# A change to a kernel

A Trainium2 kernel in Tile. Each change is traced through the code before it is run; then its result is given, and at the end why.

## The inputs

From the reference program:

~~~python
D_MODEL = 1024
BATCH = 1
SEQ = 2048
DEPTH = 2
DEC_BATCH = 1
DEC_SEQ = 256
PAST_LEN = 128
PLE_DIM = 256
GRID_W = 64
HEAD_DIM = 64
QBLK = 128
EPS = 1e-6
ROPE_THETA = 10000.0
A_HEADS = 8
A_KV_HEADS = 2
A_GROUPS = A_HEADS // A_KV_HEADS
A_WIDTH = A_HEADS * HEAD_DIM
A_KV_WIDTH = A_KV_HEADS * HEAD_DIM
B_HEADS = 4
B_QK_WIDTH = B_HEADS * 2 * HEAD_DIM
B_V_DIM = 2 * HEAD_DIM
B_WIDTH = B_HEADS * B_V_DIM
AB_SPLITS = (A_WIDTH, A_KV_WIDTH, A_KV_WIDTH, A_WIDTH, B_QK_WIDTH, B_QK_WIDTH, B_WIDTH, B_WIDTH)
AB_OFFSETS = tuple(int(v) for v in np.cumsum(AB_SPLITS)[:-1])
AB_IN = int(sum(AB_SPLITS))
AB_OUT = A_WIDTH + B_WIDTH
ALIBI_SLOPES = tuple(2.0 ** (-8.0 * (h + 1) / B_HEADS) for h in range(B_HEADS))
C_WIDTH = D_MODEL
POOL_WINDOWS = (2, 4, 8, 16)
C_GROUPS = len(POOL_WINDOWS)
C_GRP = C_WIDTH // C_GROUPS
N_EVEN = (DEPTH + 1) // 2
N_ODD = DEPTH // 2
kernel_name = "hybrid_gqa_diffattn_pool_encoder"
F32 = jnp.float32
_drawn_inputs = setup_inputs
def setup_inputs(seed: int = 0) -> dict:
    key = jax.random.key(seed)
    ks = jax.random.split(key, 24)
    nrm = lambda k, shape, s: jax.random.normal(k, shape, F32) * s
    gain = lambda k, shape: 1.0 + 0.05 * jax.random.normal(k, shape, F32)
    return {
        "x_prompt": nrm(ks[0], (BATCH, SEQ, D_MODEL), 1.0),
        "x_sample": nrm(ks[1], (DEC_BATCH, DEC_SEQ, D_MODEL), 1.0),
        "p_prompt": nrm(ks[2], (DEPTH, BATCH, SEQ, PLE_DIM), 1.0),
        "p_sample": nrm(ks[3], (DEPTH, DEC_BATCH, DEC_SEQ, PLE_DIM), 1.0),
        "norm_mix": gain(ks[4], (DEPTH, D_MODEL)),
        "w_in_ab": nrm(ks[5], (N_EVEN, D_MODEL, AB_IN), D_MODEL ** -0.5),
        "qn_a": gain(ks[6], (N_EVEN, HEAD_DIM)),
        "kn_a": gain(ks[7], (N_EVEN, HEAD_DIM)),
        "qn_b": gain(ks[8], (N_EVEN, HEAD_DIM)),
        "kn_b": gain(ks[9], (N_EVEN, HEAD_DIM)),
        "lam_q1": nrm(ks[10], (N_EVEN, HEAD_DIM), 0.1),
        "lam_k1": nrm(ks[11], (N_EVEN, HEAD_DIM), 0.1),
        "lam_q2": nrm(ks[12], (N_EVEN, HEAD_DIM), 0.1),
        "lam_k2": nrm(ks[13], (N_EVEN, HEAD_DIM), 0.1),
        "subln_b": gain(ks[14], (N_EVEN, B_V_DIM)),
        "w_out_ab": nrm(ks[15], (N_EVEN, AB_OUT, D_MODEL), AB_OUT ** -0.5),
        "w_in_c": nrm(ks[16], (N_ODD, D_MODEL, 2 * C_WIDTH), D_MODEL ** -0.5),
        "w_grp_c": nrm(ks[17], (N_ODD, C_GROUPS, C_GRP, C_GRP), C_GRP ** -0.5),
        "scale_c": gain(ks[18], (N_ODD, C_WIDTH)),
        "w_out_c": nrm(ks[19], (N_ODD, C_WIDTH, D_MODEL), C_WIDTH ** -0.5),
        "norm_ple": gain(ks[20], (DEPTH, D_MODEL)),
        "w_ple_gate": nrm(ks[21], (DEPTH, D_MODEL, D_MODEL), D_MODEL ** -0.5),
        "w_ple_proj": nrm(ks[22], (DEPTH, PLE_DIM, D_MODEL), PLE_DIM ** -0.5),
    }
def setup_inputs(seed=0):
    import zlib
    import numpy as np
    out = dict(_drawn_inputs(seed))
    spreads = {}
    factors = {'qn_a': 8.0,
     'kn_a': 8.0,
     'qn_b': 3.65,
     'kn_b': 3.103,
     'lam_q1': 127.997,
     'subln_b': 3.887,
     'scale_c': 3.037,
     'norm_ple': 13.103,
     'lam_q2': 34.768,
     'lam_k2': 8.0}
    for name, (base, spread) in spreads.items():
        noise = np.random.default_rng([zlib.crc32(name.encode()), seed]).standard_normal(out[name].shape)
        drawn = base * np.exp(spread * noise) if base else spread * noise
        out[name] = __import__('jax').numpy.asarray(drawn.astype(out[name].dtype))
    for name, factor in factors.items():
        out[name] = (out[name] * factor).astype(out[name].dtype)
    return out
~~~

## The kernel

This version passes the check below. Parts that the changes do not touch are left out, as marked.

~~~python
import math
from contextlib import ExitStack
import numpy as np
import concourse.bass as bass
import concourse.tile as tile
from concourse import mybir
from concourse._compat import with_exitstack
from concourse.masks import make_identity
F32 = mybir.dt.float32
F32R = mybir.dt.float32r
F16 = mybir.dt.float16
AF = mybir.ActivationFunctionType
# ... lines 13 to 16 left out
P = 128
D = 1024
KC = D // P
S0, S1 = 2048, 256
T = S0 + S1
EPS = 1e-6
HD = 64
LAM_INIT = 0.8 - 0.6 * math.exp(-0.3 * 0)
SEQS = [(0, S0), (S0, S1)]
# ... lines 26 to 32 stand in the diff
    ve, ac, po, pe, sy = nc.vector, nc.scalar, nc.gpsimd, nc.tensor, nc.sync
    xin = [ins["x_prompt"][0], ins["x_sample"][0]]
    pin = [ins["p_prompt"][:, 0], ins["p_sample"][:, 0]]
    yout = [outs[0][0], outs[1][0]]
    def rows(pair, t0, n):
        return pair[0][t0 : t0 + n] if t0 < S0 else pair[1][t0 - S0 : t0 - S0 + n]
    const = ctx.enter_context(tc.tile_pool(name="const", bufs=1))
    small = ctx.enter_context(tc.tile_pool(name="small", bufs=4))
# ... lines 41 to 49 stand in the diff
        return psum.tile([P, 512], F32, tag="f", name="pf", bufs=1)
    def dscratch(name, shape):
        return dram.tile(shape, F32, name=name)
    xT_d = [dscratch(f"xT{i}_d", [D, T]) for i in "hl"]
    qT_d = [dscratch(f"qT{i}_d", [D, T]) for i in "hl"]
    kT_d = [dscratch(f"kT{i}_d", [512, T]) for i in "hl"]
    v_d = [dscratch(f"v{i}_d", [T, 512]) for i in "hl"]
    yT_d = [dscratch(f"yT{i}_d", [D, T]) for i in "hl"]
    ycT_d = [dscratch(f"ycT{i}_d", [D, T]) for i in "hl"]
    gT_d = dscratch("gT_d", [D, T])
    h_d = dscratch("h_d", [T, D])
    m_d = dscratch("m_d", [D, D])
    pp_d = [dscratch(f"pp{i}_d", [T, D]) for i in range(2)]
    ident = const.tile([P, P], F32, name="ident")
# ... lines 64 to 72 left out
    gmix = [chan_col(f"gmix{i}", ins["norm_mix"][i]) for i in range(2)]
    gple = [chan_col(f"gple{i}", ins["norm_ple"][i]) for i in range(2)]
# ... lines 75 to 77 left out
    ve.tensor_scalar(out=subg, in0=subg, scalar1=1.0 - LAM_INIT, scalar2=None, op0=ALU.mult)
    lam = const.tile([P, 1], F32, name="lam")
# ... lines 80 to 86 left out
        ve.tensor_tensor(out=lp, in0=la, in1=lb, op=ALU.mult)
        ve.tensor_reduce(out=lsum[:, i : i + 1], in_=lp, axis=AX.X, op=ALU.add)
# ... lines 89 to 91 left out
    ve.tensor_tensor(out=ldif, in0=lexp[:, 0:1], in1=lexp[:, 1:2], op=ALU.subtract)
    ve.tensor_scalar(out=ldif, in0=ldif, scalar1=LAM_INIT, scalar2=None, op0=ALU.add)
# ... lines 94 to 103 left out
        po.tensor_tensor(out=r, in0=r, in1=mhalf[:, :n], op=ALU.pow)
        return r
    def split_ps(ps, hi, lo):
        ac.copy(hi, ps)
        ve.tensor_tensor(out=lo, in0=ps, in1=hi.bitcast(F32), op=ALU.subtract)
    def split_po(src, hi, lo):
        po.tensor_scalar(out=hi, in0=src, scalar1=1.0, scalar2=1.0, op0=ALU.mult, op1=ALU.mult)
        po.tensor_tensor(out=lo, in0=src, in1=hi.bitcast(F32), op=ALU.subtract)
# ... lines 112 to 123 left out
    def load_w(pool, w, rows_, cols, tag, gain=None):
        width = sum(b - a for a, b in cols)
        got = []
        for c in range(rows_ // P):
            hi = pool.tile([P, width], F32R, tag=f"{tag}h{c}", name="whi", bufs=1)
            lo = pool.tile([P, width], F32R, tag=f"{tag}l{c}", name="wlo", bufs=1)
            o = 0
            for a, b in cols:
                for x in range(a, b, 512):
                    n = min(512, b - x)
                    load_slot(w[c * P : (c + 1) * P, x : x + n], hi[:, o : o + n], lo[:, o : o + n],
                              None if gain is None else gain[:, c : c + 1])
                    o += n
            got.append((hi, lo))
        return got
    def load2(pair, tiles, at_):
        for d, t in zip(pair, tiles):
            sy.dma_start(t.bitcast(F32), at_(d))
# ... lines 142 to 144 left out
    def mm3(out, lhs, rhs, first, last):
        pe.matmul(out, lhsT=lhs[0], rhs=rhs[0], start=first, stop=False)
        pe.matmul(out, lhsT=lhs[0], rhs=rhs[1], start=False, stop=False)
        pe.matmul(out, lhsT=lhs[1], rhs=rhs[0], start=False, stop=last)
    def norm_rows(pool, xt, nb=2):
        ss = small.tile([P, 1], F32, tag="ss", name="ss")
        xn = pool.tile([P, D], F32, tag="xn", name="xn", bufs=nb)
        ac.activation(xn, xt, AF.Square, accum_out=ss)
        r = rstd_of(ss, 1.0 / D, 1)
        po.tensor_scalar(out=xn, in0=xt, scalar1=r, scalar2=1.0, op0=ALU.mult, op1=ALU.mult)
        return xn
    def transpose_rows(xn, hi, lo, col):
        for half in range(2):
            pt = pt_()
            for j in range(4):
                c = half * 4 + j
                pe.transpose(pt[:, j * P : (j + 1) * P], xn[:, c * P : (c + 1) * P], ident)
# ... lines 162 to 173 stand in the diff
            xl = p1.tile([P, KC, NB], F32R, tag="xl", name="xl")
            for tt in range(NB // P):
                xt = p1.tile([P, D], F32, tag="xt", name="xt")
                sy.dma_start(xt, rows(xin, t0 + tt * P, P))
                transpose_rows(norm_rows(p1, xt, 1), xh, xl, tt * P)
# ... lines 179 to 185 stand in the diff
        sy.dma_start(sin_t, ins["rope_sin"].rearrange("(n p) d -> p n d", p=P))
        g_a = p1c.tile([P, 10, HD], F32, name="g_a")
        for n, a, b, f in (("qn_a", 0, 8, HD ** -0.5), ("kn_a", 8, 10, 1.0)):
            g = p1c.tile([P, HD], F32, name=f"g_{n}")
            sy.dma_start(g, ins[n][0].partition_broadcast(P))
            ve.tensor_scalar(out=g_a[:, a:b], in0=g.unsqueeze(1).broadcast_to([P, b - a, HD]),
                             scalar1=f, scalar2=None, op0=ALU.mult)
        for t0 in BLOCKS:
            xh, xl = nxt
            if t0 + NB < T:
                nxt = chain(t0 + NB)
            for tt in range(NB // P):
# ... lines 198 to 218 stand in the diff
                ve.tensor_tensor(out=qr.rearrange("p (h d) -> p h d", d=HD), in0=q3,
                                 in1=cos_t[:, pos].unsqueeze(1).broadcast_to([P, 10, HD]), op=ALU.mult)
                q4 = qn.rearrange("p (h i s d) -> p h i s d", i=2, s=2, d=16)
                t4 = tmp.rearrange("p (h i s d) -> p h i s d", i=2, s=2, d=16)
                s4 = sin_t[:, pos].rearrange("p (i s d) -> p i s d", i=2, s=2)
# ... lines 224 to 236 left out
                pt = pt_()
                for j in range(4):
                    pe.transpose(pt[:, j * P : (j + 1) * P], qr[:, j * P : (j + 1) * P], ident)
                qh = p1.tile([P, 4, P], F32R, tag="qh", name="qh")
                ql = p1.tile([P, 4, P], F32R, tag="ql", name="ql")
                split_ps(pt.rearrange("p (c t) -> p c t", t=P), qh, ql)
                store2(qT_d, (qh, ql), lambda d: d[0:512, tq : tq + P].rearrange("(c p) t -> p c t", p=P))
# ... lines 244 to 252 stand in the diff
                sy.dma_start(gT_d[m2 * 256 : m2 * 256 + 256, t0 : t0 + NB].rearrange("(m p) t -> p m t", p=P), gs)
    def load_q(row0, nh, t0, n):
        got = []
        for i, d in enumerate(qT_d):
            q = at.tile([P, 512], F32R, tag=f"q{i}", name="q")
            qv = q.rearrange("p (h t) -> p h t", t=n)
            for half in range(2):
                sy.dma_start(qv[half * 64 : half * 64 + 64].bitcast(F32),
# ... lines 261 to 271 stand in the diff
            for i, s in enumerate(tiles):
                pe.transpose(pt[:, (c * 2 + i) * P : (c * 2 + i + 1) * P], s[:, (c0 + c) * P : (c0 + c + 1) * P], ident)
        ph = at.tile([P, 2, 256], F32R, tag="ph", name="ph")
# ... lines 275 to 306 stand in the diff
            r0 = g * 256 + pair * P
            gt = at.tile([P, P], F32, tag="gt", name="gt")
# ... lines 309 to 320 stand in the diff
            yt = at.tile([P, P], F32, tag="yt", name="yt")
            ve.tensor_tensor(out=yt[0:64], in0=ov[0:64, 0:P], in1=ot[0:64], op=ALU.add)
            ve.tensor_tensor(out=yt[64:128], in0=ov[64:128, P : 2 * P], in1=ot[64:128], op=ALU.add)
            po.tensor_tensor(out=yt, in0=yt, in1=gt, op=ALU.mult)
            yh = at.tile([P, P], F32R, tag="yh", name="yh")
            yl = at.tile([P, P], F32R, tag="yl", name="yl")
# ... lines 327 to 344 stand in the diff
        for i, n in enumerate(("qn_b", "kn_b")):
            sy.dma_start(gk[:, i], ins[n][0].partition_broadcast(P))
        ve.tensor_copy(gains[:, 4:8], gk[:, 1].unsqueeze(1).broadcast_to([P, 4, HD]))
        for h2 in range(2):
            o = h2 * 256
            W = load_w(pbc, wab, D, [(a + o, a + o + 256) for a in (1280, 1792, 2304, 2816)], "w1", gmix[0])
# ... lines 351 to 354 left out
            for t0 in BLOCKS:
                xh = pb.tile([P, KC, NB], F32R, tag="xh", name="xh", bufs=1)
                xl = pb.tile([P, KC, NB], F32R, tag="xl", name="xl", bufs=1)
                load2(xT_d, (xh, xl), lambda d: d[:, t0 : t0 + NB].rearrange("(c p) t -> p c t", p=P))
                for tt in range(NB // P):
                    tq = t0 + tt * P
                    ts_ = slice(tt * P, (tt + 1) * P)
                    ps = pf_()
                    for c in range(KC):
                        mm3(ps, (xh[:, c, ts_], xl[:, c, ts_]), (W[c][0][:, 0:512], W[c][1][:, 0:512]), c == 0, c == KC - 1)
                    qn = pb.tile([P, 512], F32, tag="qn", name="qn")
                    q3 = qn.rearrange("p (h d) -> p h d", d=HD)
                    ac.copy(qn, ps)
                    sq = pb.tile([P, 512], F32, tag="sq", name="sq", bufs=1)
                    ac.activation(sq, qn, AF.Square)
                    ss = small.tile([P, 8], F32, tag="qss8", name="qss")
                    ve.tensor_reduce(out=ss, in_=sq.rearrange("p (h d) -> p h d", d=HD), axis=AX.X, op=ALU.add)
                    r = rstd_of(ss, 1.0 / HD, 8)
                    ve.tensor_tensor(out=q3, in0=q3, in1=r.unsqueeze(2).broadcast_to([P, 8, HD]), op=ALU.mult)
                    po.tensor_tensor(out=q3, in0=q3, in1=gains, op=ALU.mult)
                    yield 5.1
                    pv = pf_()
# ... lines 377 to 400 left out
                gs = pb.tile([P, 2, NB], F32, tag="gs", name="gs", bufs=1)
# ... lines 402 to 404 left out
    def att_b():
        dist = kvb.tile([P, 3968], F16, name="dist")
        po.iota(dist, pattern=[[-1, 3968]], base=1920, channel_multiplier=1, allow_small_or_imprecise_dtypes=True)
        ac.activation(dist, dist, AF.Abs)
        def first(h, t0, S, q0, km, q):
            slope = 4.0 ** -(h + 1)
            am = []
            s0s = small.tile([P, 2], F32, tag="s0s", name="s0s")
            for qi in range(2):
# ... lines 414 to 439 stand in the diff
            gt = at.tile([P, 256], F32, tag="gtb", name="gt")
# ... lines 441 to 451 stand in the diff
            ve.scalar_tensor_tensor(out=yg, in0=ov, scalar=subg, in1=gt, op0=ALU.mult, op1=ALU.mult)
            pst = pt_()
            for qi in range(2):
                pe.matmul(pst[:, qi : qi + 1], lhsT=sq[:, qi * P : (qi + 1) * P], rhs=ones[:, 0:1], start=True, stop=True)
            es = small.tile([P, 2], F32, tag="es", name="es")
            ve.scalar_tensor_tensor(out=es, in0=s0s, scalar=EPS, in1=s0s, op0=ALU.mult, op1=ALU.mult)
            r = rstd_of(pst[:, 0:2], 1.0 / P, 2, extra=es)
            dg = at.tile([P, 2, P], F32, tag="dg", name="dg", bufs=1)
            for qi in range(2):
                po.tensor_scalar(out=dg[:, qi], in0=ident, scalar1=r[:, qi : qi + 1], scalar2=1.0, op0=ALU.mult, op1=ALU.mult)
            pr = pt_()
            pe.matmul(pr[:, 0:256], lhsT=ones, rhs=dg.rearrange("p a b -> p (a b)"), start=True, stop=True)
            ve.tensor_tensor(out=yg, in0=yg, in1=pr[:, 0:256], op=ALU.mult)
            yh = at.tile([P, 256], F32R, tag="yhb", name="yh")
            yl = at.tile([P, 256], F32R, tag="ylb", name="yl")
            split_po(yg, yh, yl)
            store2(yT_d, (yh, yl), lambda d: d[512 + h * P : 640 + h * P, tq : tq + 256])
        prev = None
        for h in range(4):
            km = []
            for m in range(2):
                k = kvb.tile([P, T], F32R, tag="kk", name="kk", bufs=3)
                r0 = h * P + m * HD
# ... lines 475 to 532 stand in the diff
                ph = fw.tile([P, 4, P], F32R, tag="yh", name="ph")
# ... lines 534 to 540 stand in the diff
                            (W[c][0], W[c][1]), c == 0, c == 1)
                mo = fw.tile([P, D], F32, tag="xr", name="mo")
                ac.copy(mo[:, 0:512], ps)
# ... lines 544 to 626 stand in the diff
        ZW = NB + 24
        nxt = chain(0)
        for t0 in BLOCKS:
            first = t0 in (0, S0)
            last = t0 + NB in (S0, T)
            xh, xl = nxt
            if t0 + NB < T:
                nxt = chain(t0 + NB)
            for g in range(4):
                w = WINDOWS[g]
                pg, pz = po_(), pf_()
# ... lines 638 to 719 left out
def kernel(**inputs):
# ... lines 721 to 723 left out
    arrays, ins = {}, {}
    given = {n: inputs[n] for n in _INS}
    given["rope_cos"], given["rope_sin"], given["pool_edge"] = _tables()
    for name, v in given.items():
        a = np.ascontiguousarray(v)
        arrays[f"in_{name}_dram"] = a
# ... lines 730 to 736 stand in the diff
~~~

## The check

Each version is built for the chip and then run in the instruction-level simulator with its race detector on. The run must end, and the outputs must be finite and agree with the reference within bounds. A version can fail by a data race, a semaphore race, a deadlock, NaN or inf, wrong values, a read of memory that it has not written, or a refusal by the build. The simulator fills memory that was never written with NaN and refuses most reads of bytes that still belong to an earlier tile. Tile gives a tile its slot at its first write; tiles of one tag take their slots in the order in which the code first writes them, while other ready work may be reordered; a deadlock over slots is found when the kernel is built.

## Change 1, to the kernel above

~~~diff
--- before.py
+++ after.py
@@ -26,7 +26,8 @@
 NB = 256
 BLOCKS = list(range(0, S0 + S1, NB))
 WINDOWS = (2, 4, 8, 16)
-RATIO_A, RATIO_B = 0.56, 0.37
+RATIOS = 0.7, 0.7, 0.45
+LEAD, EARLY, LATE = 0.75, 0.5, 2
 @with_exitstack
 def trunk_kernel(ctx: ExitStack, tc: tile.TileContext, ins, outs):
     nc = tc.nc
@@ -41,9 +42,9 @@
     psum = ctx.enter_context(tc.tile_pool(name="psum", bufs=1, space=PSUM))
     dram = ctx.enter_context(tc.tile_pool(name="dram", bufs=1, space=DRAM))
     def pa():
-        return psum.tile([P, 1024], F32, tag="a", name="pa", bufs=2)
+        return psum.tile([P, 512], F32, tag="a", name="pa", bufs=3)
     def pt_():
-        return psum.tile([P, 512], F32, tag="t", name="pt", bufs=2)
+        return psum.tile([P, 512], F32, tag="t", name="pt", bufs=3)
     def po_():
         return psum.tile([P, 512], F32, tag="o", name="po", bufs=1)
     def pf_():
@@ -162,12 +163,12 @@
             cs = slice(half * 4, half * 4 + 4)
             split_ps(pt.rearrange("p (c t) -> p c t", t=P), hi[:, cs, col : col + P], lo[:, cs, col : col + P])
     wab = ins["w_in_ab"][0]
-    keep = ExitStack()
-    kvA = keep.enter_context(tc.tile_pool(name="kvA", bufs=1, reuse_waits="tile"))
+    keep, kvA_ = ExitStack(), ExitStack()
+    kvA = kvA_.enter_context(tc.tile_pool(name="kvA", bufs=1, side="right", reuse_waits="tile"))
     kA = kvA.tile([P, 2, T], F32R, name="kA")
     vA = kvA.tile([P, T // P, 2, 2, HD], F32R, name="vA")
-    with tc.tile_pool(name="p1c", bufs=1, side="right", reuse_waits="tile") as p1c, \
-            tc.tile_pool(name="p1", bufs=2, side="right", reuse_waits="tile") as p1:
+    with tc.tile_pool(name="p1c", bufs=1, reuse_waits="tile") as p1c, \
+            tc.tile_pool(name="p1", bufs=2, reuse_waits="tile") as p1:
         W = []
         def chain(t0):
             xh = p1.tile([P, KC, NB], F32R, tag="xh", name="xh")
@@ -179,7 +180,8 @@
             store2(xT_d, (xh, xl), lambda d: d[:, t0 : t0 + NB].rearrange("(c p) t -> p c t", p=P))
             return xh, xl
         nxt = chain(0)
-        W = load_w(p1c, wab, D, [(0, 768), (768, 1280)], "w1", gmix[0])
+        W = load_w(p1c, wab, D, [(0, 768)], "w1", gmix[0])
+        W2 = load_w(p1c, wab, D, [(768, 1280)], "w2", gmix[0])
         cos_t = p1c.tile([P, S0 // P, HD], F32, name="cos_t")
         sin_t = p1c.tile([P, S0 // P, HD], F32, name="sin_t")
         sy.dma_start(cos_t, ins["rope_cos"].rearrange("(n p) d -> p n d", p=P))
@@ -198,21 +200,23 @@
                 tq = t0 + tt * P
                 ti = tq // P
                 ts_ = slice(tt * P, (tt + 1) * P)
-                ps = pa()
+                ps = pa(), pa()
                 for c in range(KC):
-                    for a, b in ((0, 512), (512, 768)):
-                        mm3(ps[:, a:b], (xh[:, c, ts_], xl[:, c, ts_]),
+                    for p_, a, b in ((ps[0], 0, 512), (ps[1], 512, 768)):
+                        mm3(p_[:, : b - a], (xh[:, c, ts_], xl[:, c, ts_]),
                             (W[c][0][:, a:b], W[c][1][:, a:b]), c == 0, c == KC - 1)
                 qr = p1.tile([P, 640], F32, tag="qr", name="qr")
-                ac.activation(qr, ps[:, :640], AF.Square)
+                ac.activation(qr[:, 0:512], ps[0], AF.Square)
+                ac.activation(qr[:, 512:640], ps[1][:, 0:128], AF.Square)
                 ss = small.tile([P, 10], F32, tag="qss10", name="qss")
                 ve.tensor_reduce(out=ss, in_=qr.rearrange("p (h d) -> p h d", d=HD), axis=AX.X, op=ALU.add)
                 r = rstd_of(ss, 1.0 / HD, 10)
-                split_ps(ps[:, 640:768].rearrange("p (g d) -> p g d", d=HD), vA[:, ti, :, 0], vA[:, ti, :, 1])
+                split_ps(ps[1][:, 128:256].rearrange("p (g d) -> p g d", d=HD), vA[:, ti, :, 0], vA[:, ti, :, 1])
                 qn = p1.tile([P, 640], F32, tag="qn", name="qn", bufs=1)
                 q3 = qn.rearrange("p (h d) -> p h d", d=HD)
-                ve.tensor_tensor(out=q3, in0=ps[:, :640].rearrange("p (h d) -> p h d", d=HD),
-                                 in1=r.unsqueeze(2).broadcast_to([P, 10, HD]), op=ALU.mult)
+                for p_, a, b in ((ps[0], 0, 8), (ps[1], 8, 10)):
+                    ve.tensor_tensor(out=q3[:, a:b], in0=p_[:, : (b - a) * HD].rearrange("p (h d) -> p h d", d=HD),
+                                     in1=r[:, a:b].unsqueeze(2).broadcast_to([P, b - a, HD]), op=ALU.mult)
                 pos = (tq % S0) // P
                 tmp = p1.tile([P, 640], F32, tag="qtmp", name="qtmp", bufs=1)
                 po.tensor_tensor(out=qn, in0=qn, in1=g_a.rearrange("p h d -> p (h d)"), op=ALU.mult)
@@ -244,9 +248,9 @@
             for m2 in range(2):
                 pg = (po_, pf_)[m2]()
                 for m in range(2):
-                    ms = slice(768 + (m2 * 2 + m) * P, 768 + (m2 * 2 + m + 1) * P)
+                    ms = slice((m2 * 2 + m) * P, (m2 * 2 + m + 1) * P)
                     for c in range(KC):
-                        mm3(pg[:, m * NB : (m + 1) * NB], (W[c][0][:, ms], W[c][1][:, ms]),
+                        mm3(pg[:, m * NB : (m + 1) * NB], (W2[c][0][:, ms], W2[c][1][:, ms]),
                             (xh[:, c], xl[:, c]), c == 0, c == KC - 1)
                 gs = p1.tile([P, 2, NB], F32, tag="gs", name="gs", bufs=1)
                 ac.activation(gs.rearrange("p m t -> p (m t)"), pg, AF.Silu)
@@ -261,11 +265,6 @@
                              d[row0 : row0 + nh * HD, t0 : t0 + n].rearrange("(h d) t -> d h t", d=HD))
             got.append(qv)
         return got
-    def scores(ps, q1, q2, k, n):
-        for a in range(0, n, 512):
-            b = min(a + 512, n)
-            pe.matmul(ps[:, a:b], lhsT=q1, rhs=k[:, a:b], start=True, stop=False)
-            pe.matmul(ps[:, a:b], lhsT=q2, rhs=k[:, a:b], start=False, stop=True)
     def p_split(tiles, c0):
         pt = pt_()
         for c in range(2):
@@ -275,32 +274,75 @@
         pl = at.tile([P, 2, 256], F32R, tag="pl", name="pl")
         split_ps(pt.rearrange("p (c t) -> p c t", t=256), ph, pl)
         return ph, pl
-    def row_max(nm_of, s, S, k, q1, q2, evac):
-        mx = small.tile([P, 2], F32, tag="mx", name="mx")
-        for i in range((S + 1023) // 1024):
-            w = min(1024, S - i * 1024)
-            ps = pa()
-            scores(ps, q1, q2, k[:, i * 1024 : i * 1024 + w], w)
-            evac(i, w, ps, mx)
-        n = (S + 1023) // 1024
-        ve.tensor_scalar(out=nm_of, in0=mx[:, n - 1 : n], scalar1=-1.0, scalar2=None, op0=ALU.mult)
+    def softmax(s, S, k, q1, q2, evac, sm):
+        n = (S + 511) // 512
+        mx = small.tile([P, 4], F32, tag="mx", name="mx")
+        for i in range(n):
+            w = min(512, S - i * 512)
+            ps = pa()[:, :w]
+            pe.matmul(ps, lhsT=q1, rhs=k[:, i * 512 : i * 512 + w], start=True, stop=False)
+            pe.matmul(ps, lhsT=q2, rhs=k[:, i * 512 : i * 512 + w], start=False, stop=True)
+            evac(i * 512, w, ps, mx[:, i - 1 : i] if i else None, mx[:, i : i + 1])
+            if i < n - 1:
+                yield
+        nm = small.tile([P, 1], F32, tag="nm", name="nm")
+        ve.tensor_scalar(out=nm, in0=mx[:, n - 1 : n], scalar1=-1.0, scalar2=None, op0=ALU.mult)
+        if S <= 1024:
+            ac.activation(s[:, :S], s[:, :S], AF.Exp, bias=nm, accum_out=sm)
+        else:
+            s2 = small.tile([P, 2], F32, tag="s2", name="s2")
+            for i in range(2):
+                c = slice(i * 1024, i * 1024 + 1024)
+                ac.activation(s[:, c], s[:, c], AF.Exp, bias=nm, accum_out=s2[:, i : i + 1])
+            ve.tensor_tensor(out=sm, in0=s2[:, 0:1], in1=s2[:, 1:2], op=ALU.add)
+    def run(g):
+        while True:
+            try:
+                next(g)
+            except StopIteration as e:
+                return e.value
+    def paced(before, after, share, cost):
+        n, m = share
+        got = None
+        done = 0
+        b, a = before is not None, True
+        step = 0
+        while a or b:
+            step += 1
+            while a and (done < m * step / (n * LEAD) or not b):
+                try:
+                    next(after)
+                    done += 1
+                except StopIteration as e:
+                    got, a = e.value, False
+                if not b:
+                    break
+            if b:
+                try:
+                    next(before)
+                except StopIteration:
+                    b = False
+            yield cost * (EARLY if step <= n * LEAD else 1.0)
+        return got
+    def halves(S):
+        return [slice(a, min(a + 1024, S)) for a in range(0, S, 1024)]
+    ready = [0, 0]
     def att_a():
         def first(g, t0, S, qt, pair, q):
             prs = []
             for h in (pair * 2, pair * 2 + 1):
                 s = at.tile([P, S0], F32, tag="s", name="s", bufs=NS)
-                def evac(i, w, ps, mx, s=s):
-                    ve.tensor_scalar(out=s[:, i * 1024 : i * 1024 + w], in0=ps[:, :w], scalar1=1.0,
-                                     scalar2=None if i == 0 else mx[:, 0:1],
-                                     op0=ALU.mult, op1=ALU.max, accum_out=mx[:, i : i + 1])
-                nm = small.tile([P, 1], F32, tag="nm", name="nm")
-                row_max(nm, s, S, kA[:, g, t0 : t0 + S], q[0][:, h], q[1][:, h], evac)
+                def evac(c, w, ps, before, now, s=s):
+                    ve.tensor_scalar(out=s[:, c : c + w], in0=ps, scalar1=1.0, scalar2=before,
+                                     op0=ALU.mult, op1=ALU.max, accum_out=now)
                 sm = small.tile([P, 1], F32, tag="sm", name="sm")
-                ac.activation(s[:, :S], s[:, :S], AF.Exp, bias=nm, accum_out=sm)
+                yield from softmax(s, S, kA[:, g, t0 : t0 + S], q[0][:, h], q[1][:, h], evac, sm)
                 rs = small.tile([P, 1], F32, tag="rs", name="rs")
                 ve.reciprocal(rs, sm)
-                po.tensor_scalar(out=s[:, :S], in0=s[:, :S], scalar1=rs, scalar2=1.0, op0=ALU.mult, op1=ALU.mult)
+                for c in halves(S):
+                    po.tensor_scalar(out=s[:, c], in0=s[:, c], scalar1=rs, scalar2=1.0, op0=ALU.mult, op1=ALU.mult)
                 prs.append(s)
+                yield
             return prs
         def second(g, t0, S, qt, pair, prs):
             tq = t0 + qt * P
@@ -309,12 +351,19 @@
             sy.dma_start(gt, gT_d[r0 : r0 + P, tq : tq + P])
             ov = po_()
             nk = S // P
-            for c0 in range(0, nk, 2):
-                ph, pl = p_split(prs, c0)
+            def products(c0, ph, pl):
                 for c in range(2):
                     v = vA[:, t0 // P + c0 + c, g].rearrange("p r d -> p (r d)")
                     pe.matmul(ov[:, 0:256], lhsT=v, rhs=ph[:, c], start=c0 + c == 0, stop=False)
                     pe.matmul(ov[:, 0:256], lhsT=v, rhs=pl[:, c], start=False, stop=c0 + c == nk - 1)
+            late = []
+            for c0 in range(0, nk, 2):
+                late.append((c0, *p_split(prs, c0)))
+                if len(late) > LATE:
+                    products(*late.pop(0))
+                yield
+            for x in late:
+                products(*x)
             ot = at.tile([P, P], F32, tag="ot", name="ot")
             ac.copy(ot[0:64], ov[64:128, 0:P])
             ac.copy(ot[64:128], ov[0:64, P : 2 * P])
@@ -327,18 +376,19 @@
             split_po(yt, yh, yl)
             store2(yT_d, (yh, yl), lambda d: d[r0 : r0 + P, tq : tq + P])
         prev = None
-        for g in range(2):
-            for t0, S in SEQS:
-                for qt in range(S // P):
+        for t0, S in SEQS:
+            for qt in range(S // P):
+                for g in range(2):
                     q = load_q(g * 256, 4, t0 + qt * P, P)
                     for pair in range(2):
                         u = (g, t0, S, qt, pair)
-                        prs = first(*u, q)
-                        if prev is not None:
-                            second(*prev)
+                        n = max(2, S // 256)
+                        prs = yield from paced(second(*prev) if prev else None, first(*u, q), (n, n), 10.2 / 8)
                         prev = (*u, prs)
-                        yield 10.2 * S / S0
-        second(*prev)
+                        if g == 0 and pair == 0:
+                            ready[0] = t0 + qt * P
+        run(second(*prev))
+        ready[0] = T
     def proj_b():
         gains = pbc.tile([P, 8, HD], F32, name="gains")
         gk = pbc.tile([P, 2, HD], F32, name="gk")
@@ -414,26 +464,27 @@
                 off = 1920 - (q0 + qi) * P
                 sc, sums = [], []
                 for m in range(2):
-                    s = at.tile([P, S0], F32, tag="s", name="s", bufs=NS)
-                    def evac(i, w, ps, mx, s=s, off=off):
+                    s = sB.tile([P, S0], F32, tag="s", name="s")
+                    def evac(c, w, ps, before, now, s=s, off=off):
                         ve.tensor_tensor_reduce(
-                            out=s[:, i * 1024 : i * 1024 + w], in0=ps[:, :w],
-                            in1=dist[:, off + i * 1024 : off + i * 1024 + w],
+                            out=s[:, c : c + w], in0=ps, in1=dist[:, off + c : off + c + w],
                             op0=ALU.subtract, op1=ALU.max, scale=slope,
-                            scalar=-3.0e38 if i == 0 else mx[:, 0:1], accum_out=mx[:, i : i + 1])
-                    nm = small.tile([P, 1], F32, tag="nm", name="nm")
+                            scalar=-3.0e38 if before is None else before, accum_out=now)
                     qs = slice(qi * P, (qi + 1) * P)
-                    row_max(nm, s, S, km[m][:, t0 : t0 + S], q[0][:, m, qs], q[1][:, m, qs], evac)
                     sm = s0s[:, qi : qi + 1] if m == 0 else small.tile([P, 1], F32, tag="sm", name="sm")
-                    ac.activation(s[:, :S], s[:, :S], AF.Exp, bias=nm, accum_out=sm)
+                    yield from softmax(s, S, km[m][:, t0 : t0 + S], q[0][:, m, qs], q[1][:, m, qs], evac, sm)
                     sc.append(s)
                     sums.append(sm)
+                    if m == 0:
+                        yield
                 c = small.tile([P, 1], F32, tag="cc", name="cc")
                 ve.reciprocal(c, sums[1])
                 ve.tensor_tensor(out=c, in0=c, in1=sums[0], op=ALU.mult)
-                po.tensor_scalar(out=sc[1][:, :S], in0=sc[1][:, :S], scalar1=c, scalar2=lam, op0=ALU.mult, op1=ALU.mult)
-                po.tensor_tensor(out=sc[0][:, :S], in0=sc[0][:, :S], in1=sc[1][:, :S], op=ALU.subtract)
+                for k in halves(S):
+                    po.tensor_scalar(out=sc[1][:, k], in0=sc[1][:, k], scalar1=c, scalar2=lam, op0=ALU.mult, op1=ALU.mult)
+                    po.tensor_tensor(out=sc[0][:, k], in0=sc[0][:, k], in1=sc[1][:, k], op=ALU.subtract)
                 am.append(sc[0])
+                yield
             return am, s0s
         def second(h, t0, S, q0, v, am, s0s):
             tq = t0 + q0 * P
@@ -441,11 +492,18 @@
             sy.dma_start(gt, gT_d[512 + h * P : 640 + h * P, tq : tq + 256])
             nk = S // P
             ov = po_()[:, 0:256]
-            for c0 in range(0, nk, 2):
-                ph, pl = p_split(am, c0)
+            def products(c0, ph, pl):
                 for c in range(2):
                     kc = t0 // P + c0 + c
                     mm3(ov, (v[0][:, kc], v[1][:, kc]), (ph[:, c], pl[:, c]), c0 + c == 0, c0 + c == nk - 1)
+            late = []
+            for c0 in range(0, nk, 2):
+                late.append((c0, *p_split(am, c0)))
+                if len(late) > LATE:
+                    products(*late.pop(0))
+                yield
+            for x in late:
+                products(*x)
             sq = at.tile([P, 256], F32, tag="sqb", name="sq")
             ac.activation(sq, ov, AF.Square)
             yg = at.tile([P, 256], F32, tag="yg", name="yg")
@@ -475,58 +533,65 @@
                 for half in range(2):
                     sy.dma_start(k[half * 64 : half * 64 + 64].bitcast(F32), kT_d[half][r0 : r0 + HD, :])
                 km.append(k)
-            v = [kvb.tile([P, T // P, P], F32R, tag=f"v{i}", name="v", bufs=1) for i in range(2)]
+            v = [at.tile([P, T // P, P], F32R, tag=f"v{i}", name="v", bufs=1) for i in range(2)]
             load2(v_d, v, lambda d: d[:, h * P : (h + 1) * P].rearrange("(n p) d -> p n d", p=P))
             for t0, S in SEQS:
                 for q0 in range(0, S // P, 2):
                     q = load_q(512 + h * P, 2, t0 + q0 * P, 256)
-                    got = first(h, t0, S, q0, km, q)
-                    if prev is not None:
-                        second(*prev)
+                    n = max(2, S // 256)
+                    got = yield from paced(second(*prev) if prev else None, first(h, t0, S, q0, km, q), (n, 2 * n), 15.6 / 8)
+                    if h == 3:
+                        ready[1] = t0 + q0 * P
                     prev = (h, t0, S, q0, v, *got)
-                    yield 15.6 * S / S0
-        second(*prev)
-    def proj_early():
-        W = load_w(fw, ins["w_out_ab"][0], 512, [(0, D)], "wo")
+        run(second(*prev))
+        ready[1] = T
+    flush = False
+    def fill_ps():
+        return pa() if flush else pf_()
+    def proj_out(k0):
+        W = load_w(fw, ins["w_out_ab"][0][k0 : k0 + 512], 512, [(0, D)], "wo")
         yield 0.1
         for tq in range(0, T, P):
+            while ready[k0 // 512] < tq + P:
+                yield 0.0
             yh = fw.tile([P, 4, P], F32R, tag="yh", name="yh")
             yl = fw.tile([P, 4, P], F32R, tag="yl", name="yl")
-            load2(yT_d, (yh, yl), lambda d: d[0:512, tq : tq + P].rearrange("(c p) t -> p c t", p=P))
+            load2(yT_d, (yh, yl), lambda d: d[k0 : k0 + 512, tq : tq + P].rearrange("(c p) t -> p c t", p=P))
             xr = fw.tile([P, D], F32, tag="xr", name="xr")
-            sy.dma_start(xr, rows(xin, tq, P))
+            sy.dma_start(xr, h_d[tq : tq + P] if k0 else rows(xin, tq, P))
             for a in (0, 512):
-                ps = pf_()
+                ps = fill_ps()
                 for c in range(4):
                     mm3(ps, (yh[:, c], yl[:, c]), (W[c][0][:, a : a + 512], W[c][1][:, a : a + 512]), c == 0, c == 3)
                 ve.tensor_tensor(out=xr[:, a : a + 512], in0=ps, in1=xr[:, a : a + 512], op=ALU.add)
                 yield 2.55
             sy.dma_start(h_d[tq : tq + P], xr)
-        for layer in range(2):
-            W = load_w(fw, ins["w_ple_proj"][layer], 256, [(0, D)], "wo")
-            for tq in range(0, T, P):
-                pl = fw.tile([P, 256], F32, tag="pl", name="pl", bufs=1)
-                sy.dma_start(pl, rows([pin[0][layer], pin[1][layer]], tq, P))
-                pt = pf_()
+    def proj_ple(layer):
+        W = load_w(fw, ins["w_ple_proj"][layer], 256, [(0, D)], "wo")
+        for tq in range(0, T, P):
+            pl = fw.tile([P, 256], F32, tag="pl", name="pl", bufs=1)
+            sy.dma_start(pl, rows([pin[0][layer], pin[1][layer]], tq, P))
+            pt = pt_()
+            for c in range(2):
+                pe.transpose(pt[:, c * P : (c + 1) * P], pl[:, c * P : (c + 1) * P], ident)
+            ph = fw.tile([P, 4, P], F32R, tag="yh", name="ph")
+            pq = fw.tile([P, 4, P], F32R, tag="yl", name="pq")
+            split_ps(pt[:, 0:256].rearrange("p (c t) -> p c t", t=P), ph[:, 0:2], pq[:, 0:2])
+            xr = fw.tile([P, D], F32, tag="xr", name="xr")
+            for a in (0, 512):
+                ps = fill_ps()
                 for c in range(2):
-                    pe.transpose(pt[:, c * P : (c + 1) * P], pl[:, c * P : (c + 1) * P], ident)
-                ph = fw.tile([P, 4, P], F32R, tag="yh", name="ph")
-                pq = fw.tile([P, 4, P], F32R, tag="yl", name="pq")
-                split_ps(pt[:, 0:256].rearrange("p (c t) -> p c t", t=P), ph[:, 0:2], pq[:, 0:2])
-                xr = fw.tile([P, D], F32, tag="xr", name="xr")
-                for a in (0, 512):
-                    ps = pf_()
-                    for c in range(2):
-                        mm3(ps, (ph[:, c], pq[:, c]), (W[c][0][:, a : a + 512], W[c][1][:, a : a + 512]), c == 0, c == 1)
-                    ac.copy(xr[:, a : a + 512], ps)
-                    yield 1.4
-                sy.dma_start(pp_d[layer][tq : tq + P], xr)
+                    mm3(ps, (ph[:, c], pq[:, c]), (W[c][0][:, a : a + 512], W[c][1][:, a : a + 512]), c == 0, c == 1)
+                ac.copy(xr[:, a : a + 512], ps)
+                yield 1.4
+            sy.dma_start(pp_d[layer][tq : tq + P], xr)
+    def fold_c():
         for g in range(4):
             W = load_w(fw, ins["w_grp_c"][0, g], 256, [(0, 256)], "wo")
             for k in range(0, KC, 2):
                 wu = fw.tile([P, D], F32, tag="xr", name="wu")[:, 0:512].rearrange("p (k c) -> p k c", k=2)
                 sy.dma_start(wu, ins["w_in_c"][0][k * P : k * P + 256, g * 256 : g * 256 + 256].rearrange("(k p) c -> p k c", p=P))
-                pt = pf_()
+                pt = pt_()
                 for i in range(2):
                     for c in range(2):
                         pe.transpose(pt[:, (i * 2 + c) * P : (i * 2 + c + 1) * P], wu[:, i, c * P : (c + 1) * P], ident)
@@ -534,7 +599,7 @@
                 pq = fw.tile([P, 4, P], F32R, tag="yl", name="pq")
                 split_ps(pt.rearrange("p (c t) -> p c t", t=P), ph, pq)
                 yield 0.4
-                ps = pf_()
+                ps = fill_ps()
                 for i in range(2):
                     for c in range(2):
                         mm3(ps[:, i * 256 : i * 256 + 256], (ph[:, i * 2 + c], pq[:, i * 2 + c]),
@@ -544,83 +609,131 @@
                 sy.dma_start(m_d[k * P : k * P + 256, g * 256 : g * 256 + 256].rearrange("(k p) j -> p k j", p=P),
                              mo[:, 0:512].rearrange("p (k j) -> p k j", k=2))
                 yield 1.4
-    def drive(main, fill, ratio):
+    def proj_early():
+        yield from proj_out(0)
+        yield from proj_ple(0)
+        yield from fold_c()
+        yield from proj_out(512)
+        yield from proj_ple(1)
+    def drive(main, fill, ratio, whole=True):
         done = used = 0.0
         for t in main:
             done += t
             while used < done * ratio:
                 f = next(fill, None)
-                if f is None:
+                if f is None and not whole:
+                    return
+                if not f:
                     break
                 used += f
-        for f in fill:
-            pass
     NS = 5
-    with tc.tile_pool(name="attA", bufs=2, side="right", reuse_waits="tile") as at, \
-            tc.tile_pool(name="pbc", bufs=1, reuse_waits="tile") as pbc, \
-            tc.tile_pool(name="pb", bufs=1, reuse_waits="tile") as pb:
-        drive(att_a(), proj_b(), RATIO_A)
+    main, fill = att_a(), proj_early()
+    with tc.tile_pool(name="attA", bufs=2, side="right", reuse_waits="tile") as at:
+        with tc.tile_pool(name="pbc", bufs=1, reuse_waits="tile") as pbc, \
+                tc.tile_pool(name="pb", bufs=1, reuse_waits="tile") as pb:
+            drive(main, proj_b(), RATIOS[0], whole=False)
+        fw = keep.enter_context(tc.tile_pool(name="fw", bufs=2, reuse_waits="tile"))
+        drive(main, fill, RATIOS[1])
+    kvA_.close()
+    with tc.tile_pool(name="kvb", bufs=2, reuse_waits="tile") as kvb, \
+            tc.tile_pool(name="attB", bufs=2, side="right", reuse_waits="tile") as at, \
+            tc.tile_pool(name="sB", bufs=7, side="right", reuse_waits="tile") as sB:
+        drive(att_b(), fill, RATIOS[2])
+    flush = True
+    for _ in fill:
+        pass
     keep.close()
-    NS = 7
-    with tc.tile_pool(name="attB", bufs=2, side="right", reuse_waits="tile") as at, \
-            tc.tile_pool(name="fw", bufs=2, reuse_waits="tile") as fw, \
-            tc.tile_pool(name="kvb", bufs=2, reuse_waits="tile") as kvb:
-        drive(att_b(), proj_early(), RATIO_B)
     work = ctx.enter_context(tc.tile_pool(name="work", bufs=2, reuse_waits="tile"))
+    def gate_half(pw, layer, W, n_, tq, a, pg, sg, xr, dst):
+        for c in range(KC):
+            mm3(pg, (n_[0][:, c], n_[1][:, c]), (W[c][0][:, a : a + 512], W[c][1][:, a : a + 512]), c == 0, c == KC - 1)
+        ac.activation(sg[:, a : a + 512], pg, AF.Sigmoid)
+        if a:
+            pp = pw.tile([P, D], F32, tag="pp", name="pp", bufs=1)
+            sy.dma_start(pp, pp_d[layer][tq : tq + P])
+            ve.tensor_tensor(out=sg, in0=pp, in1=sg, op=ALU.mult)
+            po.tensor_tensor(out=xr, in0=xr, in1=sg, op=ALU.add)
+            sy.dma_start(dst, xr)
+    with tc.tile_pool(name="ple0", bufs=2, side="right", reuse_waits="tile") as pw:
+        WG = load_w(pw, ins["w_ple_gate"][0], D, [(0, D)], "wg", gple[0])
+        def normed(tq):
+            xr = work.tile([P, D], F32, tag="xr", name="xr", bufs=3)
+            sy.dma_start(xr, h_d[tq : tq + P])
+            return xr, norm_rows(work, xr, 1)
+        def turned(xn):
+            nh = work.tile([P, KC, P], F32R, tag="yh", name="nh")
+            nl = work.tile([P, KC, P], F32R, tag="yl", name="nl")
+            transpose_rows(xn, nh, nl, 0)
+            return nh, nl
+        xr, xn = normed(0)
+        n_ = turned(xn)
+        for tq in range(0, T, P):
+            more = tq + P < T
+            sg = pw.tile([P, D], F32, tag="sg", name="sg", bufs=1)
+            if more:
+                xr2, xn = normed(tq + P)
+            gate_half(pw, 0, WG, n_, tq, 0, po_(), sg, xr, h_d[tq : tq + P])
+            if more:
+                n2 = turned(xn)
+            gate_half(pw, 0, WG, n_, tq, 512, pf_(), sg, xr, h_d[tq : tq + P])
+            if more:
+                xr, n_ = xr2, n2
     def out_ple(side, w_out, k0, yT, layer, dst):
         kc = KC - k0 // P
-        with tc.tile_pool(name=f"opw{layer}", bufs=1, side=side, reuse_waits="tile") as pw:
-            WO = load_w(pw, w_out[k0:D], D - k0, [(0, D)], "wo")
-            WG = load_w(pw, ins["w_ple_gate"][layer], D, [(0, D)], "wg", gple[layer])
+        with ExitStack() as ws:
+            wp = [ws.enter_context(tc.tile_pool(name=f"wd{g}", bufs=1, reuse_waits="tile")) for g in range(4)]
+            pw = ws.enter_context(tc.tile_pool(name=f"opw{layer}", bufs=1, reuse_waits="tile"))
+            WO, WG = [], []
+            for g in range(4):
+                k = (g % 2) * 512
+                if g < 2:
+                    WO += load_w(wp[g], w_out[k : k + 512], 512, [(0, D)], "wo")
+                else:
+                    WG += load_w(wp[g], ins["w_ple_gate"][layer][k : k + 512], 512, [(0, D)], "wg",
+                                 gple[layer][:, k // P : k // P + 4])
             def head(tq):
                 yh = work.tile([P, KC, P], F32R, tag="yh", name="yh")
                 yl = work.tile([P, KC, P], F32R, tag="yl", name="yl")
                 load2(yT, (yh[:, :kc], yl[:, :kc]), lambda d: d[k0:D, tq : tq + P].rearrange("(c p) t -> p c t", p=P))
-                xr = work.tile([P, D], F32, tag="xr", name="xr")
+                xr = work.tile([P, D], F32, tag="xr", name="xr", bufs=3)
                 sy.dma_start(xr, h_d[tq : tq + P])
-                ps = pa()
-                for c in range(kc):
-                    for a in (0, 512):
-                        mm3(ps[:, a : a + 512], (yh[:, c], yl[:, c]),
-                            (WO[c][0][:, a : a + 512], WO[c][1][:, a : a + 512]), c == 0, c == kc - 1)
-                ve.tensor_tensor(out=xr, in0=ps, in1=xr, op=ALU.add)
-                return xr, norm_rows(work, xr, 1)
-            nxt = head(0)
+                for a in (0, 512):
+                    ps = pa()
+                    for c in range(kc):
+                        mm3(ps, (yh[:, c], yl[:, c]), (WO[c][0][:, a : a + 512], WO[c][1][:, a : a + 512]), c == 0, c == kc - 1)
+                    ve.tensor_tensor(out=xr[:, a : a + 512], in0=ps, in1=xr[:, a : a + 512], op=ALU.add)
+                    if a == 0:
+                        yield
+                yield xr, norm_rows(work, xr, 1)
+            nxt = list(head(0))[1]
             for tq in range(0, T, P):
                 xr, xn = nxt
                 nh = pw.tile([P, KC, P], F32R, tag="nh", name="nh", bufs=1)
                 nl = pw.tile([P, KC, P], F32R, tag="nl", name="nl", bufs=1)
-                if tq + P < T:
-                    nxt = head(tq + P)
+                step = head(tq + P) if tq + P < T else iter((None, None))
+                next(step)
                 transpose_rows(xn, nh, nl, 0)
-                pg = pa()
-                for c in range(KC):
-                    for a in (0, 512):
-                        mm3(pg[:, a : a + 512], (nh[:, c], nl[:, c]),
-                            (WG[c][0][:, a : a + 512], WG[c][1][:, a : a + 512]), c == 0, c == KC - 1)
-                pp = pw.tile([P, D], F32, tag="pp", name="pp", bufs=1)
-                sy.dma_start(pp, pp_d[layer][tq : tq + P])
+                nxt = next(step)
                 sg = pw.tile([P, D], F32, tag="sg", name="sg", bufs=1)
-                ac.activation(sg, pg, AF.Sigmoid)
-                ve.tensor_tensor(out=sg, in0=pp, in1=sg, op=ALU.mult)
-                po.tensor_tensor(out=xr, in0=xr, in1=sg, op=ALU.add)
-                sy.dma_start(dst(tq), xr)
-    out_ple("left", ins["w_out_ab"][0], 512, yT_d, 0, lambda t: h_d[t : t + P])
-    with tc.tile_pool(name="plc", bufs=1, side="right", reuse_waits="tile") as pc:
+                for a, pg in ((0, po_()), (512, pf_())):
+                    gate_half(pw, layer, WG, (nh, nl), tq, a, pg, sg, xr, dst(tq))
+    with ExitStack() as ws:
+        wp = [ws.enter_context(tc.tile_pool(name=f"wc{g}", bufs=1, reuse_waits="tile")) for g in range(4)]
+        pc = ws.enter_context(tc.tile_pool(name="plc", bufs=1, reuse_waits="tile"))
         edge = pc.tile([P, 4, 16], F32, name="edge")
         sy.dma_start(edge, ins["pool_edge"].rearrange("w e -> (w e)").partition_broadcast(P).rearrange("p (w e) -> p w e", e=16))
         wc = ins["w_in_c"][0]
         WU, WG = [], []
         for g in range(4):
-            WU.append(load_w(pc, m_d, D, [(g * 256, g * 256 + 256)], f"wu{g}", gmix[1]))
-            WG.append(load_w(pc, wc, D, [(D + g * 256, D + g * 256 + 256)], f"wv{g}", gmix[1]))
+            WU.append(load_w(wp[g], m_d, D, [(g * 256, g * 256 + 256)], f"wu{g}", gmix[1]))
+            WG.append(load_w(wp[g], wc, D, [(D + g * 256, D + g * 256 + 256)], f"wv{g}", gmix[1]))
         zc = pc.tile([P, 4, 2, 16], F32, name="zc")
         sc_ = pc.tile([P, 4, 2, 8], F32, name="sc_")
         def chain(t0):
             xh = work.tile([P, KC, NB], F32R, tag="yh", name="xh")
             xl = work.tile([P, KC, NB], F32R, tag="yl", name="xl")
             for tt in range(NB // P):
-                xt = work.tile([P, D], F32, tag="xr", name="xt")
+                xt = work.tile([P, D], F32, tag="xr", name="xt", bufs=3)
                 sy.dma_start(xt, h_d[t0 + tt * P : t0 + (tt + 1) * P])
                 transpose_rows(norm_rows(work, xt, 1), xh, xl, tt * P)
             return xh, xl
@@ -730,7 +843,7 @@
         ins[name] = nc.dram_tensor(f"in_{name}_dram", a.shape, mybir.dt.from_np(a.dtype), kind="ExternalInput").ap()
     outs = [nc.dram_tensor(f"out_{i}_dram", s, mybir.dt.from_np(np.dtype(d)), kind="ExternalOutput").ap()
             for i, (s, d) in enumerate(_OUTS)]
-    with tile.TileContext(nc) as tc:
+    with tile.TileContext(nc, schedule_with_timeline_sim=True) as tc:
         trunk_kernel(tc, ins, outs)
     r = _run(nc, [arrays], core_ids=[0])
     return tuple(r.results[0][f"out_{i}_dram"] for i in range(len(_OUTS)))
~~~

### Trace

1. Hunks in order.
- Constants: RATIOS, LEAD, EARLY, LATE replace RATIO_A and RATIO_B.
- PSUM: tag a goes from 2 tiles of 1024 to 3 of 512, tag t from 2 to 3.
- kvA moves to the right side in its own stack; p1c and p1 move left.
- Phase 1: weights split into W and W2; ps becomes two tiles; the gate uses W2 columns from 0.
- Attention: `softmax`, `run`, `paced`, `halves` and `ready` replace `scores` and `row_max`; `second` becomes a generator with `late`; att_a loops tokens outside g; att_b takes s from sB and v from at.
- Fill: proj_out(k0), proj_ple, fold_c; `drive` gains `whole` and loses its final drain; fw is opened in the middle of att_a.
- Tail: gate_half and a ple0 pass over h_d; out_ple loads weights from four pools; xr gets 3 buffers; plc gets four weight pools on the left.
- TileContext gets `schedule_with_timeline_sim=True`.

2. PSUM count. A 512-float fp32 tile is one 2 KiB bank. Before: 2·2 + 2 + 1 + 1 = 8. After: 3 + 3 + 1 + 1 = 8. The Trainium skill's PSUM page gives 8 banks. It fits, and each matmul output stays in one bank.

3. Phase 1 columns. ps[0] holds 0..511 and ps[1] holds 512..767 at 0..255. q and k are ten heads of 64, 640 columns: 512 from ps[0] and `ps[1][:, 0:128]`; v is `ps[1][:, 128:256]`. The multiply by r uses heads 0:8 and 8:10. W2 covers 768..1280, and ms for m2=1, m=1 is 384..512. The two accumulation groups alternate over c but lie in different banks, so one group's start flag clears nothing of the other's.

4. `softmax`. For S=2048, n=4: chunk 0 has before=None and writes mx[:,0:1]; chunk 3 reads mx[:,2:3] and writes mx[:,3:4], the running maximum that nm negates. For S=256, n=1, so mx[:,0:1] serves and there are no yields. The exponent runs in two 1024 halves into s2, whose sum is sm; with m=0 that sm is a column of s0s. The att_b offset is off + c, with c already multiplied by 512. Pool operands in `halves` are SBUF s tiles, legal for GpSimd.

5. `late` against two slots. `late.append((c0, *p_split(prs, c0)))` makes a third ph while two are pending, and ph has 2 buffers. Is that a slot cycle? The third ph's first write waits for the first ph's release, after `products(0)`. Those matmuls are written later but need only ph0, pl0, the v values and ov. They are ready work on TensorE, so they may go ahead of the waiting ScalarE copy. The third pt can wait in one of the three t banks, and ov's previous tile is drained by reads that need no later pt. No cycle. The last products have c0 + c = nk-1 = 15, so the stop flag is right.

6. s slots. att_a: two tiles being read plus two being written is 4, under NS=5. att_b: prev am is 2 and first fills up to 4, 6 under 7. v with one buffer: head h+1's load waits for the reads in second(prev), which do not need it.

7. `paced` results. `first` returns via StopIteration, so got is prs, or (am, s0s), matching `(*u, prs)` and `*got`. With prev None, b is False and each step takes one next of after until it ends. When the loop exits both generators are exhausted, so prev has been fully written.

8. `ready`. In att_a it is set at g=0, pair=0 after second of the previous tile's g=1, pair=1 has run; at qt=1, ready[0]=128 and rows 0..127 of all heads are emitted. In att_b only h=3 sets it, after the other heads. proj_out waits for `ready >= tq + P`, so its yT_d load is traced after the stores. The 0.0 yield breaks drive's loop, and after att_b both entries are T, so the final drain ends.

9. Does proj_b finish? With whole=False, if main ends first, the rest of proj_b is never emitted. Main's budget: per 2048 unit, n=m=8; first has 8 yields, second 8, so 9 steps: 6·0.5 + 3 = 6, times 1.275 = 7.65. Sixty-four units give 489.6. The first short unit runs 9 steps: 8.5·1.275 = 10.84. Seven more give 1.5·1.275 each, 13.39. Sum 513.8, times 0.7 = 359.7.
proj_b visibly yields 5.1 in 2·9·2 = 36 places, 183.6. Its remaining yields, those for v and the gates among them, are in left-out lines. By matmul count they could add 36·2.55 + 18·5.1, for a total near 367, which would be short by a little. The printed lines do not fix those values. If proj_b did not finish, att_b would read q, k, v or gT rows nothing wrote. This stays open as the main risk.

10. Pool order. pbc and pb close on the left while attA stays on the right; `return` inside the for leaves main alive, as the outer name holds it. fw opens on the left. attA closes, then kvA_, both on the right. kvb, attB and sB close before keep closes fw. Each side is last-in first-out. att_b keeps the old bytes: s moves to sB, v to attB.

11. h_d order. proj_out(0) stores x plus the A half; proj_out(512) reads `h_d[tq : tq + P]` and adds the B half; ple0 reads it after the final drain and stores back. pp_d[0] and m_d are written by proj_ple(0) and fold_c; pp_d[1] last in the drain. Every DRAM tile has its writer traced before its reader.

12. wo holds 4 chunks, later 2, in fold_c with fewer columns; the slot takes the maximum. In fold_c, pt is fully split before the yield. The f bank is evacuated before each yield.

13. ple0 and out_ple. `list(head(0))[1]` is (xr, xn). For the last tq, iter((None, None)) serves both nexts. xn has one buffer, but the new norm follows transpose_rows of the old. xr needs two of three. In ple0, yh needs current and next: two. `gple[layer][:, k // P : k // P + 4]` with c 0..3 gives the matching gain columns. gate_half a=512 multiplies the whole sg after both sigmoids.

14. Space in the tail: out_ple weights 131072, pw 16384, work 32768 + 12288 + 4096 = 49152; 196608 in all. The growth is 4096. About 208 KiB is about 212,800, leaving about 16,200 for const, small and any staging, whose full list is left out, so the total cannot be formed.

15. Forecast. Indices, slots, DRAM order and pool stacks close. The riskiest new access is att_b's load of kT_d, v_d and qT_d, closed only if proj_b runs out inside `drive(main, proj_b(), RATIOS[0], whole=False)`; the budget of 359.7 is close to its estimated work, and the deciding yields are unprinted. On the printed lines no fault is certain, so a pass is forecast, with a read of unwritten DRAM as the alternative.

Verdict before the run: it passes the check (chance of passing: 64 in 100).

### Result

The version produced NaN or inf.

~~~text
NonfiniteError: kTh_d_70 has 16384 nan elements, 11.11111111111111%
~~~

## Trying a fix

Step 9 found it. The 16384 NaNs in `kTh_d_70` are 64 rows by 256 tokens, 11.11% of one 64 by 2304 load of `k`: one unwritten block, likely the last. A `whole=False` drive must exhaust `proj_b` before `pbc` and `pb` close, whatever the ratio.

~~~diff
--- before.py
+++ after.py
@@ -627,4 +627,7 @@
                     break
                 used += f
+        if not whole:
+            for _ in fill:
+                pass
     NS = 5
     main, fill = att_a(), proj_early()
~~~

When `att_a` ends first, the rest of `proj_b` is now emitted inside its own pools, so every row of `kT_d`, `v_d`, `qT_d` and `gT_d` has a writer before `att_b` loads it. No tile or byte is added; `proj_early` then starts under `att_b` and ends in the final drain. The risk is a race or wrong value in the later stages, which the NaN may have hidden; the build itself already went through, so a pass is likelier. Chance of passing: 84 in 100.

The patched version passed the check.

The run confirms that exhausting `proj_b` inside its pools removes the failure; it does not show which block was missing, and the patched version was not run on a chip. The patch cures the fault. Whatever `proj_b` has left when `att_a` ends is emitted after it, as the drain before the change did; the rest stays interleaved with `att_a`. A larger `RATIOS[0]` or cost in `paced` could also let `proj_b` finish, but would leave completion resting on an estimate.

## Why change 1 failed

The deciding rule is in the code: a generator that nobody exhausts emits no further instructions. Before the change, `for f in fill: pass` at the end of `drive` guaranteed completion; the later `for _ in fill` drains only `proj_early`. A chip would be harmed: no instruction writes that key block, so attention would use whatever DRAM held.

The trace in hindsight. Step 15 went wrong: it says that DRAM order closes, and it forecasts a pass. Step 9 named the risk and left it open. Its budget recounts correctly, and its estimate of about 367 for proj_b already exceeded 359.7, yet step 15 says "On the printed lines no fault is certain, so a pass is forecast".

What deserved more weight was the printed deletion of the drain in `drive`: before, completion did not depend on a ratio; after, it depended on a cost estimate. The 5.1 yield covers 24 matmuls of 512 columns, and `proj_out` charges 2.55 for 12, so the same rate likely priced the omitted work and put the need above the budget. The exact remaining yields are in left-out lines.

Step 10's pool order holds, but it does not say that proj_b might still be suspended when pbc and pb close. Step 11's claim that every DRAM tile has its writer traced before its reader contradicts step 9's open question and is false for `kT_d`.

To carry over. When filler work is interleaved by a cost budget, check that something exhausts the filler before its results are read; if a change deletes that drain, sum the budget against the work and treat a shortfall as a failure.
